# A change to a kernel

A Trainium2 kernel in Tile. Each change is traced through the code before it is run; then its result is given, and at the end why.

## The inputs

From the reference program:

~~~python
D_MODEL = 1024
BATCH = 1
SEQ = 1024
DEPTH = 2
DEC_BATCH = 8
DEC_SEQ = 8
PAST_LEN = 2048
PAGE_SIZE = 128
HEAD_DIM = 64
N_HEADS = 8
N_KV_HEADS = 2
GQA_GROUP = N_HEADS // N_KV_HEADS
D_ATTN = N_HEADS * HEAD_DIM
D_KV = N_KV_HEADS * HEAD_DIM
WINDOW = 128
BLOCK = 128
D_CONV = D_MODEL // 2
CONV_WIDTH = 31
POOL_WINDOWS = (2, 4, 8, 16)
N_POOL_GROUPS = len(POOL_WINDOWS)
POOL_GROUP_DIM = D_MODEL // N_POOL_GROUPS
POOL_BUF = max(POOL_WINDOWS) - 1
D_FF = -(-(8 * D_MODEL) // (3 * 256)) * 256
N_EVEN = (DEPTH + 1) // 2
N_ODD = DEPTH // 2
D_IN_EVEN = 2 * D_CONV + D_ATTN + 2 * D_KV
RMS_EPS = 1e-6
LN_EPS = 1e-5
NEG_INF = -1e30
kernel_name = 'hybrid_conv_swa_pool_decoder_step'
_drawn_inputs = setup_inputs
def setup_inputs(seed: int = 0) -> dict:
    key = jax.random.key(seed)
    ks = jax.random.split(key, 24)
    f32 = jnp.float32
    def nrm(k, shape, scale):
        return jax.random.normal(k, shape, f32) * scale
    win_buf = min(WINDOW, PAST_LEN)
    return {
        'x_prompt': nrm(ks[0], (BATCH, SEQ, D_MODEL), 1.0),
        'x_sample': nrm(ks[1], (DEC_BATCH, DEC_SEQ, D_MODEL), 1.0),
        'cache_conv': nrm(ks[2], (N_EVEN, DEC_BATCH, CONV_WIDTH - 1, D_CONV), 0.5),
        'cache_k': nrm(ks[3], (N_EVEN, DEC_BATCH, win_buf, N_KV_HEADS, HEAD_DIM), 1.0),
        'cache_v': nrm(ks[4], (N_EVEN, DEC_BATCH, win_buf, N_KV_HEADS, HEAD_DIM), 1.0),
        'state_pool': nrm(ks[5], (N_ODD, DEC_BATCH, POOL_BUF, D_MODEL), 1.0),
        'norm_mix': 1.0 + nrm(ks[6], (DEPTH, D_MODEL), 0.02),
        'norm_ffn': 1.0 + nrm(ks[7], (DEPTH, D_MODEL), 0.02),
        'w_in': nrm(ks[8], (N_EVEN, D_MODEL, D_IN_EVEN), D_MODEL ** -0.5),
        'q_norm': 1.0 + nrm(ks[9], (N_EVEN, HEAD_DIM), 0.02),
        'k_norm': 1.0 + nrm(ks[10], (N_EVEN, HEAD_DIM), 0.02),
        'sinks': nrm(ks[11], (N_EVEN, N_HEADS), 0.5),
        'w_dw': nrm(ks[12], (N_EVEN, CONV_WIDTH, D_CONV), CONV_WIDTH ** -0.5),
        'b_dw': nrm(ks[13], (N_EVEN, D_CONV), 0.02),
        'conv_norm_g': 1.0 + nrm(ks[14], (N_EVEN, D_CONV), 0.02),
        'conv_norm_b': nrm(ks[15], (N_EVEN, D_CONV), 0.02),
        'w_out': nrm(ks[16], (N_EVEN, D_CONV + D_ATTN, D_MODEL), (D_CONV + D_ATTN) ** -0.5),
        'w_pool': nrm(ks[17], (N_ODD, N_POOL_GROUPS, POOL_GROUP_DIM, POOL_GROUP_DIM), POOL_GROUP_DIM ** -0.5),
        'pool_scale': 1.0 + nrm(ks[18], (N_ODD, D_MODEL), 0.02),
        'w_gate': nrm(ks[19], (DEPTH, D_MODEL, D_FF), D_MODEL ** -0.5),
        'w_up': nrm(ks[20], (DEPTH, D_MODEL, D_FF), D_MODEL ** -0.5),
        'w_down': nrm(ks[21], (DEPTH, D_FF, D_MODEL), D_FF ** -0.5),
    }
def setup_inputs(seed=0):
    import zlib
    import numpy as np
    out = dict(_drawn_inputs(seed))
    spreads = {}
    factors = {'norm_ffn': 3.126,
     'q_norm': 25.55,
     'sinks': 165.458,
     'b_dw': 3.269,
     'conv_norm_g': 5.577,
     'conv_norm_b': 6.514,
     'pool_scale': 73.244}
    for name, (base, spread) in spreads.items():
        noise = np.random.default_rng([zlib.crc32(name.encode()), seed]).standard_normal(out[name].shape)
        drawn = base * np.exp(spread * noise) if base else spread * noise
        out[name] = __import__('jax').numpy.asarray(drawn.astype(out[name].dtype))
    for name, factor in factors.items():
        out[name] = (out[name] * factor).astype(out[name].dtype)
    return out
~~~

## The kernel

This version passes the check below. Parts that the changes do not touch are left out, as marked.

~~~python
from collections import deque
from contextlib import ExitStack
import numpy as np
import concourse.bass as bass
import concourse.tile as tile
from concourse import mybir
from concourse.masks import make_identity
F32 = mybir.dt.float32
F32R = mybir.dt.float32r
BF16 = mybir.dt.bfloat16
AF = mybir.ActivationFunctionType
ALU = mybir.AluOpType
AX = mybir.AxisListType
PSUM = bass.MemoryType.PSUM
P = 128
D = 1024
KT = D // P
SEQ = 1024
DEC = 8
NS = DEC * DEC
FF = 2816
FT = FF // P
CW = 31
HALO = CW - 1
CT = 4
HD = 64
NH = 8
WIN = 128
PB = 15
RMS_EPS = 1e-6
LN_EPS = 1e-5
NEG = -1e30
TW = 272
NC = 4
C0 = (0, 272, 544, 816)
PC = (272, 272, 272, 208)
HALF = (slice(0, 64), slice(64, 128))
IN_FIRST = ['a0', 'g0', 'k', 'a1', 'g1', 'v', 'q0', 'q1', 'q2', 'q3']
IN_FILL = ['a2', 'g2', 'a3', 'g3']
PRE = (False, False, True, True)
NT = 7
LAG = 4000.0
LEAD = 4
NP = FT // 2
PROD = ('B11', 'B21', 'T2', 'T1', 'T3', 'B22', 'T4')
PRM = {}
def _prm_layout():
    at = 0
    for name, n in (('norm_mix', 2 * KT), ('norm_ffn', 2 * KT), ('pool_scale', KT), ('w_dw', CT * CW), ('b_dw', CT),
                    ('cn_g', CT), ('cn_b', CT), ('qg', 1), ('kg', 1), ('sinks', NH), ('sink_rows', 1), ('rcnt', 4 * 16)):
        PRM[name] = at
        at += n
    return at
NPRM = _prm_layout()
def _units():
    u = [('in', n) for n in IN_FIRST + IN_FILL]
    u += [('out', k) for k in range(KT)]
    return u
UNITS = _units()
FFN = {}
# ... lines 61 to 64 left out
POOLW = len(UNITS) + len(FFN)
OUTW = POOLW + 2
def r32(ap):
    return ap.bitcast(F32)
class Paced:
    def __init__(self, engine, rate, fixed):
        self.engine, self.rate, self.fixed, self.t = engine, rate, fixed, 0.0
# ... lines 72 to 87 left out
class Weights:
    def __init__(self, nc, w_ap, raw_pool):
        self.nc, self.w, self.raw_pool = nc, w_ap, raw_pool
        self.slots = deque()
        self.loaded, self.next, self.ahead = deque(), 0, 1
        self.ready, self.todo, self.raws = deque(), deque(), {}
    def add_pool(self, pool, n, name):
        self.slots.extendleft((pool, f"{name}{i}") for i in range(n))
    def raw(self, i):
        t = self.raw_pool.tile([P, 1024], F32, tag="raw", name="raw")
        self.nc.sync.dma_start(out=t, in_=self.w[i])
        return t
    def slot(self):
        pool, nm = self.slots[0]
        self.slots.rotate(-1)
        hi = pool.tile([P, 1024], F32R, tag=nm + "h", name="whi")
        lo = pool.tile([P, 1024], F32R, tag=nm + "l", name="wlo")
        return hi, lo
    def load(self, convert=True):
        if self.next >= len(UNITS):
            return
# ... lines 109 to 114 left out
        def conv():
            self.S.activation(hi, raw, AF.Copy, scale=scale)
            if scale == 1.0:
                self.V.tensor_tensor(lo, raw, r32(hi), ALU.subtract)
            else:
                self.V.scalar_tensor_tensor(lo, raw, scale, r32(hi), ALU.mult, ALU.subtract)
# ... lines 121 to 123 left out
    def take(self, n):
        while len(self.loaded) < n + self.ahead and self.next < len(UNITS):
            self.load()
        return [self.loaded.popleft() for _ in range(n)]
    def split(self, src, n=1024):
        hi, lo = self.slot()
        self.S.activation(hi[:, :n], src[:, :n], AF.Copy)
        self.V.tensor_tensor(lo[:, :n], src[:, :n], r32(hi[:, :n]), ALU.subtract)
        self.ready.append((hi, lo))
    def gate_up(self, l, j):
        r = {}
        def get(n):
            if n not in r:
                r[n] = self.raw(FFN[l, j, n])
            return r[n]
        def sums():
            for n in ('A21', 'A22'):
                get(n)
            r['S1'] = self.sums.tile([P, 1024], F32, tag="S1", name="S1")
            self.V.tensor_tensor(r['S1'], r['A21'], r['A22'], ALU.add)
            self.V.tensor_tensor(r['A21'], r['A11'], r['A21'], ALU.subtract)
            self.V.tensor_tensor(r['A11'], r['S1'], r['A11'], ALU.subtract)
            self.split(r['A11'])
        def s4():
            self.V.tensor_tensor(r['A12'], r['A12'], r['A11'], ALU.subtract)
            self.split(r['A12'])
        return [lambda: self.split(get('A11')), lambda: self.split(get('A12')), sums, lambda: self.split(r['S1']),
                lambda: self.split(r['A21']), s4, lambda: self.split(r['A22'])]
    def down(self, l, j):
        return [lambda: self.split(self.raw(FFN[l, j, 'D0'])), lambda: self.split(self.raw(FFN[l, j, 'D1']))]
    def pool(self, g):
        def f():
            t = self.raw_pool.tile([P, 1024], F32, tag="raw", name="raw")
            self.nc.sync.dma_start(out=t[:, :512], in_=self.w[POOLW + g // 2][:, g % 2 * 512:g % 2 * 512 + 512])
            self.split(t, 512)
        return [f]
    def out(self, o):
        return [lambda: self.split(self.raw(OUTW + o))]
    def advance(self):
        while self.todo and len(self.ready) < LEAD:
            self.todo.popleft()()
    def get(self):
        if not self.ready:
            self.todo.popleft()()
        u = self.ready.popleft()
        self.advance()
        return u
def slot(pool, i, k, dtype=F32R):
    return pool.tile([P, k, 4 * TW // k], dtype, tag=f"x{i}", name=f"x{i}")
class Act:
    def __init__(self, pool, base):
        self.pool, self.base, self.t = pool, base, {}
    def pair(self, p):
        if p not in self.t:
            self.t[p] = tuple(slot(self.pool, self.base + 2 * p + i, 2) for i in range(2))
        return self.t[p]
    def whole(self, kt):
        return tuple(t[:, kt % 2, :] for t in self.pair(kt // 2))
    def __call__(self, kt, k):
        return tuple(t[:, kt % 2, k * TW:k * TW + TW] for t in self.pair(kt // 2))
def body(tc, I, O):
    with ExitStack() as ctx:
        ctx.enter_context(tc.manual_schedule(engines={mybir.EngineType.PE}))
        _body(ctx, tc, I, O)
def _body(ctx, tc, I, O):
    nc = tc.nc
    V, S, T, G = Paced(nc.vector, 1.04, 175), Paced(nc.scalar, 0.85, 190), Paced(nc.tensor, 0, 0), nc.gpsimd
    cp = ctx.enter_context(tc.tile_pool(name="const", bufs=1))
    xp = ctx.enter_context(tc.tile_pool(name="xp", bufs=1))
    tp = ctx.enter_context(tc.tile_pool(name="tp", bufs=1))
    wraw = ctx.enter_context(tc.tile_pool(name="wraw", bufs=4))
    wa = ctx.enter_context(tc.tile_pool(name="wa", bufs=1))
    ps_pool = tc.tile_pool(name="ps", bufs=8, space=PSUM)
    ps = ps_pool.__enter__()
    W = Weights(nc, I['w'], wraw)
    W.V, W.S = V, S
    W.add_pool(wa, 3, "wa")
    prm = cp.tile([P, NPRM], F32, name="prm")
    def pcol(name, i=0, n=1):
        return prm[:, PRM[name] + i:PRM[name] + i + n]
    spare = []
    def wide():
        return tp.tile([P, PB + 2 * TW + 1], F32, tag="t", bufs=NT, name="t")
    def both():
        return pair_of(wide())
    def pair_of(t):
        return t[:, :2 * TW].rearrange("p (c t) -> p c t", c=2)
    def tmp():
        if spare:
            return spare.pop()
        t = wide()
        spare.append(t[:, TW:2 * TW])
        return t[:, :TW]
    def small(n):
        return tp.tile([P, 8], F32, tag="sm", bufs=8, name="sm")[:, :n]
    def bank():
        return ps.tile([P, 512], F32, tag="ps", name="ps")
    def bank2():
        return pp.tile([P, 2, 512], F32, tag="pp", name="pp")[:, :, :TW]
    later, bg, bg1 = [], deque(), deque()
    def flush():
        todo, later[:] = list(later), []
        for f in todo:
            f()
        pump()
    def pump(slack=0.0):
        while (bg or bg1) and V.t < T.t + slack:
            (bg or bg1).popleft()()
        V.t = max(V.t, T.t - LAG)
    def mm3(out, pairs):
        n = len(pairs)
        for i, ((wh, wl), (xh, xl)) in enumerate(pairs):
            T.matmul(out=out, lhsT=wh, rhs=xh, start=i == 0, stop=False)
            T.matmul(out=out, lhsT=wh, rhs=xl, start=False, stop=False)
            T.matmul(out=out, lhsT=wl, rhs=xh, start=False, stop=i == n - 1)
        flush()
    def wcol(u, k):
        cs = slice(k * P, (k + 1) * P)
        return u[0][:, cs], u[1][:, cs]
    def split(dst, src):
        S.activation(dst[0], src, AF.Copy)
        V.tensor_tensor(dst[1], src, r32(dst[0]), ALU.subtract)
    def split_scaled(dst, src, g):
        S.activation(dst[0], src, AF.Identity, scale=g)
        V.scalar_tensor_tensor(dst[1], src, g, r32(dst[0]), ALU.mult, ALU.subtract)
    def rsqrt_of(r, p, e, then=None):
        r0 = wide()[:, :2 * TW]
        r0 = pair_of(r0) if len(r.shape) == 3 else r0[:, :TW]
        ev = (RMS_EPS, LN_EPS)[e]
        S.activation(r0, p, AF.Abs_reciprocal_sqrt, scale=-2.0, bias=eps[:, e:e + 1])
        S.activation(r, r0, AF.Square)
        def newton():
            V.scalar_tensor_tensor(r, p, -0.5 * ev, r, ALU.add, ALU.mult)
            V.scalar_tensor_tensor(r, r, 1.5, r0, ALU.add, ALU.mult)
            if then is not None:
                then()
        later.append(newton)
    RS, SQ = {}, {}
    def new_rs(h):
        RS[h] = tp.tile([P, 2, TW], F32, tag=f"rs{h}", bufs=1, name="rs")
    def feed(src, first, k=None):
        if first and not k:
            SQ[0] = tp.tile([P, 2, TW], F32, tag="ss", bufs=1, name="ss")
        dst = SQ[0] if k is None else SQ[0][:, k]
        if first:
            S.activation(dst, src, AF.Square)
        else:
            q = both() if k is None else tmp()
            S.activation(q, src, AF.Square)
            V.tensor_tensor(dst, dst, q, ALU.add)
    big = ctx.enter_context(tc.tile_pool(name="big", bufs=1))
    def large(i):
        return big.tile([P, 4, 2 * TW], F32, tag=f"g{i}", name=f"g{i}")
    ys = big.tile([P, CT, NS], F32, name="ys")
    conv = tc.tile_pool(name="conv", bufs=1, side="right")
    cvp = conv.__enter__()
    E = [cvp.tile([P, CT, HALO + 2 * TW], F32, name="ext"), large(1)]
    X = [Act(xp, 0), Act(xp, 8)]
    kv_pool = tc.tile_pool(name="kv", bufs=1)
    kvp = kv_pool.__enter__()
    kz = kvp.tile([P, 2, SEQ + NS], F32, name="kz")
    v_tok = kvp.tile([P, 9, P], F32, name="v_tok")
    v_rest = []
    x0_pool = tc.tile_pool(name="x0", bufs=1)
    x0p = x0_pool.__enter__()
    ones_d = cp.tile([P, P], F32, name="ones_d")
    V.memset(ones_d, -0.5 / D)
    eps = cp.tile([P, 2], F32, name="eps")
    V.memset(eps[:, 0:1], RMS_EPS)
    V.memset(eps[:, 1:2], LN_EPS)
    ones_h = cp.tile([P, P], F32, name="ones_h")
# ... lines 295 to 297 left out
    ident = cp.tile([P, P], F32, name="ident")
    make_identity(nc, ident)
    ones_v = cp.tile([P, P], F32, name="ones_v")
    V.memset(ones_v, -0.5 / 512)
    V.memset(E[0][:, :, 0:HALO], 0.0)
    x0h = [x0p.tile([P, KT, 2 * TW], F32, name=f"x0{h}") for h in range(2)]
# ... lines 304 to 313 left out
    G.memset(kz[0:HD, 1, :], 0.0)
    for kt in range(KT):
        if kt in (1, 4):
            w0.pop(0)()
        split_scaled(X[0](kt, 0), x0[0][:, kt, :], pcol('norm_mix', kt))
    def measure(c):
        if c % 2 == 0:
            new_rs(c // 2)
        rs, b = RS[c // 2][:, c % 2], bank()[:, :TW]
        if c == 0:
            T.matmul(out=b, lhsT=ones_d, rhs=SQ[0][:, 0], start=True, stop=True)
        else:
            for kt in range(KT):
                q = tmp()
                S.activation(q, x0[c][:, kt, :], AF.Square)
                T.matmul(out=b, lhsT=ones_d, rhs=q, start=kt == 0, stop=kt == KT - 1)
        rsqrt_of(rs, b, 0)
        def operands():
            for kt in range(KT):
                if PRE[c]:
                    V.tensor_tensor(x0[c][:, kt, :], x0[c][:, kt, :], rs, ALU.mult)
                split_scaled(X[c // 2](kt, c % 2), x0[c][:, kt, :], pcol('norm_mix', kt))
        if c:
            later.append(operands)
    def scaled(b, c):
        if PRE[c]:
            return b
        t = tmp()
        V.tensor_tensor(t, b, RS[c // 2][:, c % 2], ALU.mult)
        return t
    V.tensor_scalar(pcol('qg'), pcol('qg'), HD ** -0.5, None, ALU.mult)
    def conv_taps(ct, h):
        e, n, a = E[h][:, ct], (2 * TW, SEQ - 2 * TW)[h], []
        def tap(k):
            wk = pcol('w_dw', ct * CW + k)
            if k == CW - 1:
                a.append((cvp, tp)[h].tile([P, 2 * TW], F32, tag=f"ca{h}", bufs=1, name="ca")[:, :n])
                V.tensor_scalar(a[0], e[:, k:k + n], wk, pcol('b_dw', ct), ALU.mult, ALU.add)
            else:
                V.scalar_tensor_tensor(a[0] if k else e[:, 0:n], e[:, k:k + n], wk, a[0], ALU.mult, ALU.add)
            if h and k == 0:
                S.activation(e[:, n:n + NS], ys[:, ct], AF.Identity, bias=pcol('b_dw', ct))
        return [lambda k=k: tap(k) for k in reversed(range(CW))]
    def conv_sample(ct, es):
        w = pcol('w_dw', ct * CW, CW)
        def part(i):
            pr = wraw.tile([P, 1024], F32, tag="raw", name="raw")[:, :32 * CW]
            pr = pr.rearrange("p (t b k) -> p t b k", t=DEC, b=4)
            for t in range(DEC):
                V.tensor_tensor(pr[:, t], es[:, 4 * i:4 * i + 4, t:t + CW],
                                w.unsqueeze(1).broadcast_to([P, 4, CW]), ALU.mult)
            V.tensor_reduce(out=ys[:, ct].rearrange("p (i b t) -> p i t b", i=2, t=DEC)[:, i], in_=pr, axis=AX.X, op=ALU.add)
        return [lambda i=i: part(i) for i in range(2)]
    class Layer:
        def __init__(self, h):
            self.h = h
            e = [E[h][:, ct, 0:2 * TW] for ct in range(CT)]
            e2 = [pair_of(x) for x in e]
            mb = bank2()
            for ct in range(CT):
                for k in range(2):
                    T.matmul(out=mb[:, k], lhsT=ones_v, rhs=e2[ct][:, k], start=ct == 0, stop=ct == CT - 1)
            def center():
                sqs = []
                for ct in range(CT):
                    V.scalar_tensor_tensor(e2[ct], mb, 2.0, e2[ct], ALU.mult, ALU.add)
                    sq = both()
                    S.activation(sq, e2[ct], AF.Square)
                    sqs.append(sq)
                later.append(lambda: var(sqs))
            def var(sqs):
                vb = bank2()
                for ct in range(CT):
                    for k in range(2):
                        T.matmul(out=vb[:, k], lhsT=ones_v, rhs=sqs[ct][:, k], start=ct == 0, stop=ct == CT - 1)
                r = pair_of((cvp, tp)[h].tile([P, 2 * TW], F32, tag=f"ca{h}", bufs=1, name="ca"))
                rsqrt_of(r, vb, 1, lambda: out(r))
            def out(r):
                for ct in range(CT):
                    V.tensor_tensor(e2[ct], e2[ct], r, ALU.mult)
                    S.activation(e[ct], e[ct], AF.Silu, scale=pcol('cn_g', ct), bias=pcol('cn_b', ct))
            later.append(center)
    def conv_split(h, y):
        for p in range(2):
            split(y.pair(2 + p), E[h][:, 2 * p:2 * p + 2, 0:2 * TW])
    def project(u, c):
        b = bank()[:, :TW]
        mm3(b, [(wcol(u, k), X[c // 2](k, c % 2)) for k in range(KT)])
        return b
    class Glu:
        def __init__(self, ct):
            self.ct = ct
            self.es = cvp.tile([P, DEC, HALO + DEC], F32, tag="exts", bufs=2, name="exts")
            G.dma_start(out=self.es[:, :, 0:HALO], in_=I['cconv'][:, ct])
            self.u = W.take(2)
        def a(self, c):
            self.b = project(self.u[0], c)
        def g(self, c):
            b, bg_ = self.b, project(self.u[1], c)
            if self.ct == 0 and c == 0:
                measure(0)
            later.append(lambda: self.out(c, b, bg_))
        def out(self, c, b, bg_):
            ct, es, h, o = self.ct, self.es, c // 2, HALO + c % 2 * TW
            th = tmp()
            S.activation(th, scaled(bg_, c), AF.Tanh, scale=0.5)
            ar = scaled(b, c)
            pump(1300.0)
            V.scalar_tensor_tensor(E[h][:, ct, o:o + PC[c]], th[:, :PC[c]], 1.0, ar[:, :PC[c]], ALU.add, ALU.mult)
            if c == 1:
                S.activation(E[1][:, ct, 0:HALO], E[0][:, ct, 2 * TW:], AF.Copy)
                bg.extend(conv_taps(ct, 0))
            if c == NC - 1:
                V.scalar_tensor_tensor(es[:, :, HALO:], th[:, 208:272].rearrange("p (b t) -> p b t", b=DEC), 1.0,
                                       ar[:, 208:272].rearrange("p (b t) -> p b t", b=DEC), ALU.add, ALU.mult)
                bg.extend(conv_sample(ct, es))
                bg1.extend(conv_taps(ct, 1))
                G.dma_start(out=O['conv_p'][:, ct], in_=E[1][:, ct, SEQ - 2 * TW:SEQ - 2 * TW + HALO])
                G.dma_start(out=O['conv_s'][:, ct], in_=es[:, :, DEC:])
    def head_norm(b, c, dsts, g):
        us, sq = scaled(b, c), tmp()
        S.activation(sq, us, AF.Square)
        def fin():
            m = bank()[:, :TW]
            T.matmul(out=m, lhsT=ones_h, rhs=sq, start=True, stop=True)
            r = tmp()
            def out():
                for rows, dst in dsts:
                    V.scalar_tensor_tensor(dst, us[rows], g[rows], r[rows], ALU.mult, ALU.mult)
            rsqrt_of(r, m, 0, out)
        later.append(fin)
    def values(b, c):
        w, n = TW, 16 * c
        vt = kvp.tile([P, 48 + TW], F32, tag="vt", bufs=2, name="vt")
# ... lines 448 to 451 left out
        else:
            V.tensor_tensor(vt[:, n:n + w], b, RS[c // 2][:, c % 2], ALU.mult)
        v_rest.append(vt[:, 2 * P:2 * P + 16 * (c + 1)])
        if c == NC - 1:
            G.dma_start(out=O['v_p'], in_=vt[:, 128:256])
            G.dma_start(out=O['v_s'], in_=vt[:, 256:320])
        def fin():
            tb = bank()
            for j in range(2):
                T.transpose(out=tb[:, j * P:(j + 1) * P], in_=vt[:, j * P:(j + 1) * P], identity=ident)
            S.activation(v_tok[:, 2 * c:2 * c + 2, :], tb[:, :2 * P].rearrange("p (j d) -> p j d", d=P), AF.Copy)
            if c == NC - 1:
                tb = bank()
                T.transpose(out=tb[0:NS, 0:P], in_=vt[:, 256:320], identity=ident)
                S.activation(v_tok[0:NS, 8, :], tb[0:NS, 0:P], AF.Copy)
        later.append(fin)
    def heads(name, u, c):
        b = project(u, c)
        o = C0[c]
        if name == 'k':
            head_norm(b, c, [(HALF[kv], kz[HALF[kv], kv, o:o + TW]) for kv in range(2)], pcol('kg'))
        elif name == 'v':
            values(b, c)
        else:
            head_norm(b, c, [(slice(0, P), Q[c // 2][:, int(name[1]), c % 2 * TW:c % 2 * TW + TW])], pcol('qg'))
    gl = Glu(0)
    u, = W.take(1)
    for c in range(NC):
        gl.a(c)
        if c == 0:
            for kt in range(KT):
                feed(x0[0][:, kt, :], kt == 0, 0)
        gl.g(c)
        if c + 1 < NC:
            measure(c + 1)
        if c == 0:
            w0.pop(0)()
        heads('k', u, c)
    flush()
    x0_pool.__exit__(None, None, None)
    att = tc.tile_pool(name="att", bufs=1)
    ap = att.__enter__()
    Q = [ap.tile([P, 4, 2 * TW], F32, name="q0"), large(0)]
    q4 = ap.tile([P, 4, P], F32, name="q4")
    bias = ap.tile([P, NH, 2 * P], BF16, name="bias")
    bias_s = ap.tile([P, 4, 192], BF16, name="bias_s")
    for i in range(2):
        bt = ap.tile([P, 4, 256], F32, tag="P", bufs=2, name="P")
        nc.sync.dma_start(out=bt, in_=I['bias'][:, 4 * i:4 * i + 4])
        S.activation(bias[:, 4 * i:4 * i + 4], bt, AF.Copy)
    bt = ap.tile([P, 4, 256], F32, tag="P", bufs=2, name="P")
    nc.sync.dma_start(out=bt[:, :, :192], in_=I['bias_s'])
    S.activation(bias_s, bt[:, :, :192], AF.Copy)
    qbd = ap.tile([P, DEC, 2, 32], F32, name="qbd")
    G.memset(qbd, 0.0)
    for name in IN_FIRST[3:]:
        if name[0] == 'a':
            gl = Glu(int(name[1]))
            for c in range(NC):
                gl.a(c)
                gl.g(c)
        elif name[0] != 'g':
            u, = W.take(1)
            for c in range(NC):
                heads(name, u, c)
    def q_block(n):
        o = n * P - 2 * TW
        if n < 4:
            return Q[0][:, :, n * P:(n + 1) * P]
        return q4 if n == 4 else Q[1][:, :, o:o + P]
    fill = deque()
    for ct in (2, 3):
        gl = []
        def open_glu(ct=ct, gl=gl):
            gl.append(Glu(ct))
        for c in range(NC):
            def fa(c=c, gl=gl, open_glu=open_glu):
                if not gl:
                    open_glu()
                gl[0].a(c)
            fill.append(fa)
            fill.append(lambda c=c, gl=gl: gl[0].g(c))
    def filler():
        if fill:
            fill.popleft()()
        else:
            flush()
    G.dma_start(out=O['k_old'], in_=I['ck_nat'])
    G.dma_start(out=O['v_old'], in_=I['cv_nat'])
    ck = ap.tile([P, DEC, P], F32, tag="P", bufs=2, name="P")
    nc.sync.dma_start(out=ck, in_=I['ck'])
    cv = ap.tile([P, DEC, P], F32, tag="PT", bufs=2, name="PT")
    nc.sync.dma_start(out=cv, in_=I['cv'])
    filler()
    filler()
    S.activation(q4[:, :, 0:32], Q[0][:, :, 4 * P:2 * TW], AF.Copy)
    S.activation(q4[:, :, 32:P], Q[1][:, :, 0:96], AF.Copy)
    k_new = ap.tile([P, P], F32, name="k_new")
    for kv, rows in enumerate(HALF):
        G.dma_start(out=O['k_p'][rows], in_=kz[rows, kv, SEQ - P:SEQ])
        G.dma_start(out=O['k_s'][rows], in_=kz[rows, kv, SEQ:])
# ... lines 553 to 562 left out
        def over():
            V.tensor_tensor(den, den, es_, ALU.add)
            V.reciprocal(den, den)
            for g in range(n):
                S.activation(pt[:, g, :w], pt[:, g, :w], AF.Identity, scale=den[:, g:g + 1])
# ... lines 568 to 572 left out
    p_s = ap.tile([P, 4, 192], F32, tag="P", bufs=2, name="P")
# ... lines 574 to 579 left out
        T.matmul(out=b[:, P:2 * P], lhsT=qbd[:, 2 * t:2 * t + 2].rearrange("p b v r -> p (b v r)"), rhs=k_new,
                 start=True, stop=True)
        V.tensor_tensor_reduce(out=p_s[:, t, 0:192], in0=b[:, 0:192], in1=bias_s[:, t, :], scale=1.0, scalar=pcol('sink_rows'),
                               op0=ALU.add, op1=ALU.max, accum_out=m_s[:, t:t + 1])
    softmax(p_s, m_s, pcol('sink_rows').broadcast_to([P, 4]), 4, 192)
    filler()
    pts = ap.tile([P, 2, 512], F32, tag="PT", bufs=2, name="PT")
    tb, tb2 = bank(), bank()
    for t in range(4):
        T.transpose(out=tb[:, t * P:(t + 1) * P], in_=p_s[:, t, 0:P], identity=ident)
        T.transpose(out=tb2[0:NS, t * P:(t + 1) * P], in_=p_s[:, t, P:192], identity=ident)
    S.activation(pts[:, 0, :], tb, AF.Copy)
    V.tensor_copy(pts[0:NS, 1, :], tb2[0:NS, :])
    def sample_out():
        av = bank()
        for b in range(DEC):
            T.matmul(out=av[:, b * 64:b * 64 + 64], lhsT=cv[:, b, :], rhs=pts[:, 0, b * 64:b * 64 + 64], start=b == 0,
                     stop=False, skip_group_check=True)
        T.matmul(out=av, lhsT=v_tok[0:NS, 8, :], rhs=pts[0:NS, 1, :], start=False, stop=True, skip_group_check=True)
        for kv in range(2):
            rows = slice(kv * HD, kv * HD + HD)
            src = av[rows, :].rearrange("p (b v g t) -> p v g b t", b=DEC, v=2, g=4)[:, kv]
            dst = q_s[rows].rearrange("p g (b t) -> p g b t", b=DEC)
            for g in range(4):
                S.activation(dst[:, g], src[:, g], AF.Copy)
    steps = [(n, gp) for n in range(8) for gp in range(2)]
    probs, pts_of, avs = {}, {}, {}
    def scores(i):
        n, gp = steps[i]
        nk = P if n == 0 else 2 * P
        pt = probs[i] = ap.tile([P, 4, 256], F32, tag="P", bufs=2, name="P")
        m = small(4)
        for gi in range(2):
            g = 2 * gp + gi
            b = bank().rearrange("p (v k) -> p v k", v=2)
            T.matmul(out=b[:, :, :nk], lhsT=q_block(n)[:, g], rhs=kz[:, :, (n + 1) * P - nk:(n + 1) * P],
                     start=True, stop=True)
            for kv in range(2):
                V.tensor_tensor_reduce(out=pt[:, 2 * gi + kv, :nk], in0=b[:, kv, :nk], in1=bias[:, 2 * g + kv, 256 - nk:],
                                       scale=1.0, scalar=pcol('sinks', 2 * g + kv), op0=ALU.add, op1=ALU.max,
                                       accum_out=m[:, 2 * gi + kv:2 * gi + kv + 1])
        softmax(pt, m, pcol('sinks', gp * 4, 4), 4, nk)
    def turn(i):
        n, gp = steps[i]
        pt = probs.pop(i)
        ptt = pts_of[i] = ap.tile([P, 2, 2, 2, P], F32, tag="PT", bufs=2, name="PT")
        for j in range(1 if n == 0 else 2):
            tb = bank()
            for x in range(4):
                T.transpose(out=tb[:, x * P:(x + 1) * P], in_=pt[:, x, j * P:(j + 1) * P], identity=ident)
            S.activation(ptt[:, j], tb.rearrange("p (g v q) -> p v g q", g=2, v=2), AF.Copy)
    def values_out(i):
# ... lines 632 to 636 left out
        for j in range(nh):
            for kv, rows in enumerate(HALF):
                T.matmul(out=av[rows, gp * 256:gp * 256 + 256], lhsT=v_tok[:, n + 1 - nh + j, rows],
                         rhs=ptt[:, j, kv].rearrange("p g q -> p (g q)"), start=j == 0, stop=j == nh - 1,
                         skip_group_check=True)
        if gp == 1:
            av = av.rearrange("p (g q) -> p g q", g=4)
            if n == 4:
                S.activation(Q[0][:, :, 4 * P:2 * TW], av[:, :, 0:32], AF.Copy)
                S.activation(Q[1][:, :, 0:96], av[:, :, 32:P], AF.Copy)
            else:
                S.activation(q_block(n), av, AF.Copy)
    scores(0)
    filler()
    sample_out()
    scores(1)
    def attn_split(h, y):
        for p in range(2):
            split(y.pair(p), Q[h][:, 2 * p:2 * p + 2, :])
    for i in range(16):
        if i != 15:
            filler()
        if i == 13:
            Y = Act(xp, 0)
            attn_split(0, Y)
        turn(i)
        if i + 2 < 16:
            scores(i + 2)
        values_out(i)
    while fill:
        filler()
    att.__exit__(None, None, None)
    kv_pool.__exit__(None, None, None)
    ps_pool.__exit__(None, None, None)
    pp = ctx.enter_context(tc.tile_pool(name="pp", bufs=4, space=PSUM))
    rp = ctx.enter_context(tc.tile_pool(name="res", bufs=1))
    wb = ctx.enter_context(tc.tile_pool(name="wb", bufs=1))
    W.add_pool(wb, 3, "wb")
    W.ahead = 2
    res = [[rp.tile([P, 4, 2 * TW], F32, name=f"res{i}") for i in range(2)], None]
    def rt(h, o):
        return res[h][o // 4][:, o % 4]
    for i in range(2):
        nc.sync.dma_start(out=res[0][i], in_=I['x0'][:, 4 * i:4 * i + 4])
    def finish(h, k=None):
        if not k:
            new_rs(h)
        b = bank2()
        for i in range(2) if k is None else (k,):
            T.matmul(out=b[:, i], lhsT=ones_d, rhs=SQ[0][:, i], start=True, stop=True)
        rsqrt_of(RS[h] if k is None else RS[h][:, k], b if k is None else b[:, k], 0)
    def operands(h, goff):
        x, n = {}, {}
        def value(m, i):
            n[m] = slot(xp, i, 4, F32)
            return n[m]
        def norm(m, i, k, q):
            value(m, i)
            for j in range(4):
                kt = 4 * q + j
                V.scalar_tensor_tensor(n[m][:, j], pair_of(rt(h, kt))[:, k], pcol('norm_ffn', goff + kt), RS[h][:, k],
                                       ALU.mult, ALU.mult)
        def cut(m, i):
            x[m] = slot(xp, i, 4), slot(xp, i + 1, 4)
            split(x[m], n[m])
        def diff(m, a, b, i):
            out = n[i] if i in n else value(m, i)
            V.tensor_tensor(out, n[a], n[b], ALU.subtract)
            n[m] = out
        def job(f, *a):
            return lambda: f(*a)
        first = [job(norm, 'B11', 0, 0, 0), job(cut, 'B11', 2), job(norm, 'B21', 14, 0, 1), job(cut, 'B21', 4)]
        rest = [job(norm, 'B12', 1, 1, 0), job(diff, 'T1', 'B12', 'B11', 12), job(norm, 'B22', 10, 1, 1),
                job(diff, 'T2', 'B22', 'T1', 13), job(cut, 'T2', 6), job(cut, 'T1', 8), job(diff, 'T4', 'B21', 'T2', 0),
                job(diff, 'T3', 'B22', 'B12', 'B12'), job(cut, 'B22', 12), job(cut, 'T3', 10), job(cut, 'T4', 14)]
        return x, deque(first), deque(rest)
    ua = W.take(4)
    for o in range(KT):
        b = bank2()
        for k in range(2):
            mm3(b[:, k], [(wcol(u, o), Y(j, k)) for j, u in enumerate(ua)])
        V.tensor_tensor(pair_of(rt(0, o)), b, pair_of(rt(0, o)), ALU.add)
        if o == 1:
            while bg:
                bg.popleft()()
            later.append(lambda: Layer(0))
    W.ahead = 0
    uc = W.take(4)
    while later:
        flush()
    conv_split(0, Y)
    build = deque()
    for k in range(2):
        for o in range(KT):
            b = bank2()
            mm3(b[:, k], [(wcol(u, o), Y(4 + j, k)) for j, u in enumerate(uc)])
            r = pair_of(rt(0, o))[:, k]
            V.tensor_tensor(r, b[:, k], r, ALU.add)
            feed(r, o == 0, k)
            if k and o in (0, 1):
                if o:
                    flush()
                else:
                    finish(0, 0)
            elif k and build:
                build.popleft()()
            if k and o == 1:
                X, build, rest = operands(0, 0)
    build.extend(rest)
    finish(0, 1)
    flush()
    while build:
        build.popleft()()
    conv.__exit__(None, None, None)
    hp = ctx.enter_context(tc.tile_pool(name="h", bufs=1, side="right"))
    W.sums = hp
    hist = [hp.tile([P, 16 + PB + TW], F32, name=f"hist{i}") for i in range(2)]
# ... lines 754 to 756 left out
    halo = hp.tile([P, KT, PB], F32, name="halo")
    V.memset(halo, 0.0)
    def product(out, w, x, s, start, stop):
        for kt in range(4):
            wh, wl = (t[:, s * 512 + kt * P:s * 512 + kt * P + P] for t in w)
            xh, xl = (t[:, kt, :] for t in x)
            T.matmul(out=out, lhsT=wh, rhs=xh, start=start and kt == 0, stop=False, skip_group_check=True)
            T.matmul(out=out, lhsT=wh, rhs=xl, start=False, stop=False, skip_group_check=True)
            T.matmul(out=out, lhsT=wl, rhs=xh, start=False, stop=stop and kt == 3, skip_group_check=True)
    def gate_up(x):
        h = [[hp.tile([P, 2, TW], F32R, tag="h" + n, bufs=4, name="h" + n) for n in 'hl'] for _ in range(2)]
        def keep(src):
            t = both()
            S.activation(t, src, AF.Copy)
            return t
        def act(f, k, src, kept):
            if kept is None:
                g = both()
                S.activation(g[:, 0], src[:, 0], AF.Silu)
                V.tensor_tensor(g[:, 0], src[:, 1], g[:, 0], ALU.mult)
            else:
                g = kept
                V.tensor_tensor(g, src, g, ALU.add)
                S.activation(g[:, 0], g[:, 0], AF.Silu)
                V.tensor_tensor(g[:, 0], g[:, 0], g[:, 1], ALU.mult)
            split((h[k][0][:, f, :], h[k][1][:, f, :]), g[:, 0])
        def step(i, dst=None):
            w = W.get()
            start = dst is None
            if start:
                dst = bank2()
            for s in range(2):
                product(dst[:, s], w, x[PROD[i]], s, start, True)
            flush()
            return dst
        a = step(0)
# ... lines 793 to 804 left out
        act(1, 0, a, None)
        flush()
        return h
    def down(half, h, after=None, beside=()):
        for d in range(2):
            w = W.get()
            for o in range(4):
                b = bank2()
                for k in range(2):
                    for f in range(2):
# ... lines 815 to 819 left out
                oo = 4 * d + o
                r = pair_of(rt(half, oo))
                V.tensor_tensor(r, b, r, ALU.add)
                if after is not None:
                    after(half, oo)
                if beside:
                    beside.popleft()()
                flush()
    def project_out(half, y):
        for o in range(KT):
            w, b = W.get(), bank2()
            for k in range(2):
                mm3(b[:, k], [(wcol(w, j), y(j, k)) for j in range(KT)])
            r = pair_of(rt(half, o))
            V.tensor_tensor(r, b, r, ALU.add)
            feed_res(half, o)
    def feed_res(half, o):
        feed(pair_of(rt(half, o)), o == 0)
    def sums(e, g, n):
        cur, wd = e, 1
        for lev in range(g + 1):
            lo = PB - (2 ** (g + 1) - 2 * wd)
            nx = wide()[:, :DEC * (PB + n)].rearrange("p (b t) -> p b t", b=DEC)
            V.tensor_tensor(nx[:, :, lo:], cur[:, :, lo:], cur[:, :, lo - wd:PB + n - wd], ALU.add)
            cur, wd = nx, 2 * wd
        return cur, 1.0 / wd
    def pool_in(c, g):
        x = slot(xp, c % 2, 4)
        r, n = RS[c // 2][:, c % 2], PC[c]
        for k in range(2):
            kt = 2 * g + k
            gain, src = pcol('norm_mix', KT + kt), pair_of(rt(c // 2, kt))[:, c % 2]
            e, d = ext[k], tmp()
            S.activation(e[:, 0:PB], halo[:, kt, :], AF.Copy)
            V.scalar_tensor_tensor(e[:, PB:PB + n], src[:, :n], gain, r[:, :n], ALU.mult, ALU.mult)
            S.activation(halo[:, kt, :], e[:, n:n + PB], AF.Copy)
            s, inv = wide(), 0.5 / 2 ** g
            w = 2 * 2 ** g
            if g == 0:
                V.tensor_tensor(s[:, PB:PB + n], e[:, PB:PB + n], e[:, PB - 1:PB - 1 + n], ALU.add)
            else:
                V.tensor_tensor_scan(s[:, 0:PB + n], e[:, 0:PB + n], hist[k][:, 16 - w:16 - w + PB + n], 0.0,
                                     ALU.add, ALU.subtract)
            V.scalar_tensor_tensor(d[:, 0:n], s[:, PB:PB + n], inv, e[:, PB:PB + n], ALU.mult, ALU.subtract)
            if c == 0:
                t = hp.tile([P, 16], F32, tag="s16", bufs=2, name="s16")
                V.tensor_tensor(t, s[:, PB:PB + 16], pcol('rcnt', 16 * g, 16), ALU.mult)
                V.tensor_tensor(d[:, 0:16], t, e[:, PB:PB + 16], ALU.subtract)
            if c == NC - 1:
                es = wide()[:, :DEC * (PB + DEC)].rearrange("p (b t) -> p b t", b=DEC)
                G.dma_start(out=es[:, :, 0:PB], in_=I['spool'][:, kt])
                V.scalar_tensor_tensor(es[:, :, PB:], src[:, n:].rearrange("p (b t) -> p b t", b=DEC), gain,
                                       r[:, n:].rearrange("p (b t) -> p b t", b=DEC), ALU.mult, ALU.mult)
                s, inv = sums(es, g, DEC)
                V.scalar_tensor_tensor(d[:, n:].rearrange("p (b t) -> p b t", b=DEC), s[:, :, PB:], inv,
                                       es[:, :, PB:], ALU.mult, ALU.subtract)
                G.dma_start(out=O['pool_s'][:, kt], in_=es[:, :, DEC:])
            split((x[:, k, :], x[:, 2 + k, :]), d)
        if c == NC - 1 and g == 3:
            G.dma_start(out=O['pool_p'], in_=halo)
        return x
    def pool_mix(half, g, xs, w):
        for o in range(2):
            b = bank2()
            for c, x in enumerate(xs):
                for k in range(2):
                    cs = slice((k * 2 + o) * P, (k * 2 + o + 1) * P)
                    T.matmul(out=b[:, c], lhsT=w[0][:, cs], rhs=x[:, k, :], start=k == 0, stop=False)
                    T.matmul(out=b[:, c], lhsT=w[0][:, cs], rhs=x[:, 2 + k, :], start=False, stop=False)
                    T.matmul(out=b[:, c], lhsT=w[1][:, cs], rhs=x[:, k, :], start=False, stop=k == 1)
            oo = 2 * g + o
            r = pair_of(rt(half, oo))
            V.scalar_tensor_tensor(r, b, pcol('pool_scale', oo), r, ALU.mult, ALU.add)
            feed_res(half, oo)
    def emit_y(h, o):
        if o % 2 == 1:
            nc.sync.dma_start(out=O[f'y{h}'][:, o - 1:o + 1, :], in_=res[h][o // 4][:, o % 4 - 1:o % 4 + 1])
    POOL_AT = {2: 0, 4: 1, 6: 2, 8: 3}
    def plan(l, pooled, mixed=False):
        for j in range(NP):
            W.todo.extend(W.gate_up(l, j))
            if j == NP - 1 and mixed:
                for o in range(KT):
                    W.todo.extend(W.out(o))
            if j:
                W.todo.extend(W.down(l, j - 1))
            if pooled and j in POOL_AT:
                W.todo.extend(W.pool(POOL_AT[j]))
        W.todo.extend(W.down(l, NP - 1))
    def half_pass(l, half, x, pooled, after, following, mixed=False):
        last, ds = None, None
        steps = deque()
        for j in range(NP):
            if pooled is not None and j == 1:
                finish(pooled)
                flush()
            if pooled is not None and j in POOL_AT:
                ds = [pool_in(c, POOL_AT[j]) for c in (2 * pooled, 2 * pooled + 1)]
            if mixed and j == NP - 2:
                while bg1:
                    bg1.popleft()()
                later.append(lambda: Layer(1))
            h = gate_up(x)
            if j == NP - 1 and mixed:
                while later:
                    flush()
                y = Act(xp, 0)
                attn_split(1, y)
                conv_split(1, y)
                res[1] = [large(0), large(1)]
                for i in range(2):
                    nc.sync.dma_start(out=res[1][i], in_=I['x1'][:, 4 * i:4 * i + 4])
                project_out(1, y)
            if j == NP - 1 and following is not None:
                nx, *parts = operands(*following)
                for p in parts:
                    steps.extend(p)
                if mixed:
                    steps.extendleft([flush, lambda: finish(1)])
            if j:
                down(half, last, beside=steps)
            if pooled is not None and j in POOL_AT:
                pool_mix(pooled, POOL_AT[j], ds, W.get())
            if pooled is not None and j == NP - 2:
                finish(pooled)
                flush()
            last = h
        down(half, last, after, beside=steps)
        while steps:
            steps.popleft()()
        return nx if following is not None else None
    plan(0, False, True)
    plan(0, True)
    plan(1, True)
    plan(1, False)
    W.advance()
    X = half_pass(0, 0, X, None, feed_res, (1, 0), mixed=True)
    X = half_pass(0, 1, X, 0, feed_res, (0, KT))
    X = half_pass(1, 0, X, 1, emit_y, (1, KT))
    half_pass(1, 1, X, None, emit_y, None)
_OUT = {'conv_p': (P, CT, HALO), 'conv_s': (P, CT, DEC, HALO), 'k_p': (P, P), 'v_p': (P, P), 'k_s': (P, NS), 'v_s': (P, NS),
        'k_old': (DEC, 120, P), 'v_old': (DEC, 120, P), 'pool_p': (P, KT, PB), 'pool_s': (P, KT, DEC, PB),
        'y0': (P, KT, 2 * TW), 'y1': (P, KT, 2 * TW)}
def layout(inp):
    f = np.float32
    A = {}
# ... lines 966 to 969 left out
    def kcols(w):
        return w.reshape(KT, P, P).transpose(1, 0, 2).reshape(P, KT * P)
# ... lines 972 to 975 left out
    for u in UNITS:
        if u[0] == 'in':
            n = u[1]
            if n[0] == 'a':
                w = w_in[:, int(n[1]) * P:int(n[1]) * P + P]
            elif n[0] == 'g':
                w = w_in[:, 512 + int(n[1]) * P:512 + int(n[1]) * P + P]
            elif n[0] == 'q':
                j = int(n[1])
                w = np.concatenate([w_in[:, 1024 + j * HD:1024 + (j + 1) * HD], w_in[:, 1024 + (4 + j) * HD:1024 + (5 + j) * HD]], 1)
            elif n == 'k':
                w = w_in[:, 1536:1664]
            else:
                w = w_in[:, 1664:1792]
            units.append(kcols(w))
        elif u[0] == 'out':
            k = u[1]
            units.append(heads[:, k].reshape(P, D) if k < 4 else w_out[(k - 4) * P:(k - 3) * P])
    for l in range(2):
        wg, wu, wd = inp['w_gate'][l], inp['w_up'][l], inp['w_down'][l]
# ... lines 996 to 1001 left out
    for u in range(2):
        w = inp['w_pool'][0][2 * u:2 * u + 2]
        units.append(w.reshape(2, 2, P, 256).transpose(2, 0, 1, 3).reshape(P, 1024))
    rows = [heads[:, k].reshape(P, D) for k in range(4)] + [w_out[k * P:(k + 1) * P] for k in range(4)]
    units += [np.concatenate([r[:, o * P:(o + 1) * P] for r in rows], 1) for o in range(KT)]
    A['w'] = np.stack(units)
    def cols(v):
        return v.reshape(-1, P).T
    prm = np.zeros((P, NPRM), f)
    def put(name, a):
        prm[:, PRM[name]:PRM[name] + a.shape[1]] = a
# ... lines 1013 to 1019 left out
    put('qg', np.tile(inp['q_norm'][0], 2)[:, None])
    put('kg', np.tile(inp['k_norm'][0], 2)[:, None])
    put('sinks', np.tile(inp['sinks'][0].reshape(2, 4).T.reshape(1, NH), (P, 1)))
    put('sink_rows', np.tile(np.repeat(inp['sinks'][0], DEC), 2)[:, None])
    pos = np.arange(16)
    put('rcnt', np.tile(np.concatenate([1.0 / np.minimum(w, pos + 1) for w in (2, 4, 8, 16)]).astype(f)[None], (P, 1)))
# ... lines 1026 to 1055 left out
    def kv_s(old, new):
        new = new.T.reshape(DEC, DEC, P)
        return c(np.concatenate([old, new], 1).reshape(1, DEC, WIN, 2, HD))
# ... lines 1059 to 1065 left out
def kernel(**inputs):
    import concourse.bacc as bacc
    from concourse.bass_utils import run_bass_kernel_spmd
    arrays = layout({k: np.asarray(v) for k, v in inputs.items()})
    nc = bacc.Bacc("TRN2", target_bir_lowering=False, num_devices=1, dynamic_dma_scratch_size=2048)
    ins = {k: nc.dram_tensor(k, a.shape, F32, kind="ExternalInput").ap() for k, a in arrays.items()}
    outs = {k: nc.dram_tensor("o_" + k, s, F32, kind="ExternalOutput").ap() for k, s in _OUT.items()}
    with tile.TileContext(nc) as tc:
        body(tc, ins, outs)
    r = run_bass_kernel_spmd(nc, [arrays], core_ids=[0])
    return unlayout({k: r.results[0]["o_" + k] for k in _OUT})
~~~

## The check

Each version is built for the chip and then run in the instruction-level simulator with its race detector on. The run must end, and the outputs must be finite and agree with the reference within bounds. A version can fail by a data race, a semaphore race, a deadlock, NaN or inf, wrong values, a read of memory that it has not written, or a refusal by the build. The simulator fills memory that was never written with NaN and refuses most reads of bytes that still belong to an earlier tile. Tile gives a tile its slot at its first write; tiles of one tag take their slots in the order in which the code first writes them, while other ready work may be reordered; a deadlock over slots is found when the kernel is built.

## Change 1, to the kernel above

~~~diff
--- before.py
+++ after.py
@@ -220,14 +220,14 @@
         return ps.tile([P, 512], F32, tag="ps", name="ps")
     def bank2():
         return pp.tile([P, 2, 512], F32, tag="pp", name="pp")[:, :, :TW]
-    later, bg, bg1 = [], deque(), deque()
+    later, bg, bg1, hold = [], deque(), deque(), []
     def flush():
         todo, later[:] = list(later), []
         for f in todo:
             f()
         pump()
     def pump(slack=0.0):
-        while (bg or bg1) and V.t < T.t + slack:
+        while (bg or bg1 and not hold) and V.t < T.t + slack:
             (bg or bg1).popleft()()
         V.t = max(V.t, T.t - LAG)
     def mm3(out, pairs):
@@ -369,10 +369,19 @@
             self.h = h
             e = [E[h][:, ct, 0:2 * TW] for ct in range(CT)]
             e2 = [pair_of(x) for x in e]
-            mb = bank2()
-            for ct in range(CT):
-                for k in range(2):
-                    T.matmul(out=mb[:, k], lhsT=ones_v, rhs=e2[ct][:, k], start=ct == 0, stop=ct == CT - 1)
+            def mean(src):
+                if h:
+                    a = both()
+                    V.tensor_tensor(a, src[0], src[1], ALU.add)
+                    for x in src[2:]:
+                        V.tensor_tensor(a, a, x, ALU.add)
+                    src = [a]
+                b = bank2()
+                for i, x in enumerate(src):
+                    for k in range(2):
+                        T.matmul(out=b[:, k], lhsT=ones_v, rhs=x[:, k], start=i == 0, stop=i == len(src) - 1)
+                return b
+            mb = mean(e2)
             def center():
                 sqs = []
                 for ct in range(CT):
@@ -382,10 +391,7 @@
                     sqs.append(sq)
                 later.append(lambda: var(sqs))
             def var(sqs):
-                vb = bank2()
-                for ct in range(CT):
-                    for k in range(2):
-                        T.matmul(out=vb[:, k], lhsT=ones_v, rhs=sqs[ct][:, k], start=ct == 0, stop=ct == CT - 1)
+                vb = mean(sqs)
                 r = pair_of((cvp, tp)[h].tile([P, 2 * TW], F32, tag=f"ca{h}", bufs=1, name="ca"))
                 rsqrt_of(r, vb, 1, lambda: out(r))
             def out(r):
@@ -486,6 +492,7 @@
             measure(c + 1)
         if c == 0:
             w0.pop(0)()
+    for c in range(NC):
         heads('k', u, c)
     flush()
     x0_pool.__exit__(None, None, None)
@@ -654,7 +661,7 @@
         for p in range(2):
             split(y.pair(p), Q[h][:, 2 * p:2 * p + 2, :])
     for i in range(16):
-        if i != 15:
+        if i not in (2, 6, 10, 15):
             filler()
         if i == 13:
             Y = Act(xp, 0)
@@ -710,6 +717,7 @@
                 job(diff, 'T2', 'B22', 'T1', 13), job(cut, 'T2', 6), job(cut, 'T1', 8), job(diff, 'T4', 'B21', 'T2', 0),
                 job(diff, 'T3', 'B22', 'B12', 'B12'), job(cut, 'B22', 12), job(cut, 'T3', 10), job(cut, 'T4', 14)]
         return x, deque(first), deque(rest)
+    hold.append(True)
     ua = W.take(4)
     for o in range(KT):
         b = bank2()
@@ -843,6 +851,12 @@
             V.tensor_tensor(nx[:, :, lo:], cur[:, :, lo:], cur[:, :, lo - wd:PB + n - wd], ALU.add)
             cur, wd = nx, 2 * wd
         return cur, 1.0 / wd
+    es2 = {}
+    def history(g):
+        t = tp.tile([P, 2 * TW], F32, tag="ca1", bufs=1, name="es")[:, :2 * DEC * (PB + DEC)]
+        es2[g] = t.rearrange("p (k b t) -> p k b t", k=2, b=DEC)
+        for k in range(2):
+            G.dma_start(out=es2[g][:, k, :, 0:PB], in_=I['spool'][:, 2 * g + k])
     def pool_in(c, g):
         x = slot(xp, c % 2, 4)
         r, n = RS[c // 2][:, c % 2], PC[c]
@@ -866,8 +880,7 @@
                 V.tensor_tensor(t, s[:, PB:PB + 16], pcol('rcnt', 16 * g, 16), ALU.mult)
                 V.tensor_tensor(d[:, 0:16], t, e[:, PB:PB + 16], ALU.subtract)
             if c == NC - 1:
-                es = wide()[:, :DEC * (PB + DEC)].rearrange("p (b t) -> p b t", b=DEC)
-                G.dma_start(out=es[:, :, 0:PB], in_=I['spool'][:, kt])
+                es = es2[g][:, k]
                 V.scalar_tensor_tensor(es[:, :, PB:], src[:, n:].rearrange("p (b t) -> p b t", b=DEC), gain,
                                        r[:, n:].rearrange("p (b t) -> p b t", b=DEC), ALU.mult, ALU.mult)
                 s, inv = sums(es, g, DEC)
@@ -892,7 +905,9 @@
             V.scalar_tensor_tensor(r, b, pcol('pool_scale', oo), r, ALU.mult, ALU.add)
             feed_res(half, oo)
     def emit_y(h, o):
-        if o % 2 == 1:
+        if h and o > 3:
+            nc.sync.dma_start(out=O[f'y{h}'][:, o, :], in_=rt(h, o))
+        elif o % 2 == 1:
             nc.sync.dma_start(out=O[f'y{h}'][:, o - 1:o + 1, :], in_=res[h][o // 4][:, o % 4 - 1:o % 4 + 1])
     POOL_AT = {2: 0, 4: 1, 6: 2, 8: 3}
     def plan(l, pooled, mixed=False):
@@ -913,6 +928,8 @@
             if pooled is not None and j == 1:
                 finish(pooled)
                 flush()
+            if pooled == 1 and j + 1 in POOL_AT:
+                history(POOL_AT[j + 1])
             if pooled is not None and j in POOL_AT:
                 ds = [pool_in(c, POOL_AT[j]) for c in (2 * pooled, 2 * pooled + 1)]
             if mixed and j == NP - 2:
@@ -948,6 +965,7 @@
         while steps:
             steps.popleft()()
         return nx if following is not None else None
+    hold.clear()
     plan(0, False, True)
     plan(0, True)
     plan(1, True)
~~~

### Trace

1. Diff, hunk by hunk.
 - `hold = []`, and `pump` loops on `bg or bg1 and not hold`: gates the second-half conv taps.
 - `Layer.mean`: for `h == 1`, VectorE adds four operands into one `both()` tile (tag `t`, 7 buffers), then two matmuls into one `bank2()`.
 - `vb = mean(sqs)`: the same for the variance.
 - A new `for c in range(NC):` ahead of `heads('k', u, c)`: takes the k projection out of the first chunk loop. This touches `X`, `later` and `bank()`.
 - `if i not in (2, 6, 10, 15)`: three fewer `filler()` calls in the attention loop.
 - `hold.append(True)` before the output projection, `hold.clear()` before the plans.
 - `es2`, `history(g)`: a `[P, 544]` tile of tag `ca1`, filled by GpSimd DMA; `pool_in` uses it for `es`.
 - `emit_y`: single-row output DMAs for `h` set and `o > 3`.
 - `history(POOL_AT[j + 1])` in `half_pass` for `pooled == 1`.

2. `hold`. Python reads the condition as `bg or (bg1 and not hold)`. With `bg` empty, `bg1` full and `hold` set, the loop stops. With `bg` full it pops `bg`, because the body is `(bg or bg1).popleft()()`. Could held taps be lost or outlive their memory? The drain `while bg1: bg1.popleft()()` at `j == NP - 2` precedes `Layer(1)`. After `conv.__exit__` these taps touch `E[1]` (`large(1)`), `ys` (in `big`), `prm` and `ca1` in `tp`; none is in `cvp`. `conv_sample`, which does use `cvp`, sits in `bg`, drained at `o == 1`. Those two drains cover it.

3. `mean` at `h == 1`. `src[0]` and `src[1]` are `[P, 2, 272]` fp32 views and `a` has that shape; `b[:, k]` takes `a[:, k]`, 272 fp32 in one bank. With one source, `start` and `stop` are both true. Multiplying the sum by `ones_v` equals summing four products. VectorE on two SBUF inputs starting at partition 0 is legal.
 Slots of tag `t`: at the first trip `a` alone is added; in `var`, four `sqs` plus `a` make five, and `r0` follows once the `sqs` have had their last reads. Could kept tiles of `gate_up`, or a half held in `spare`, push this past seven? Part of `gate_up` is left out, so that count is not formed. Nothing printed shows an excess.

4. The moved `heads('k')`. The old body of one trip was `gl.a(c)`, `gl.g(c)`, `measure(c + 1)`, then `heads('k', u, c)`. Question: which line ran the closures that `measure` queues?
 `measure(c + 1)` emits its matmuls and calls `rsqrt_of`, which ends in `later.append(newton)`. Then come `def operands()` and `if c: later.append(operands)`. `operands` is the only printed writer of `X[c // 2](kt, c % 2)` for c = 1, 2, 3; the start-up loop writes only `X[0](kt, 0)`. A queued closure runs in `flush()`. `mm3` emits all its matmuls first and calls `flush()` as its last line.
 Old trip: `heads('k', u, 0)` goes `project` → `mm3` on `X[0](k, 0)` → `flush()`, running `newton` and `operands` for chunk 1. Only afterwards did `gl.a(1)` read `X[0](k, 1)`.

5. The new order by hand.
 c = 0: `gl.a(0)` reads `X[0](k, 0)`, which is written. The squares are fed. `gl.g(0)` projects, flushes, calls `measure(0)` (queues `newton`) and queues `out`. `measure(1)` queues `newton` and `operands(1)`. `w0.pop(0)()` runs; its definition is left out, so whether it flushes cannot be read.
 c = 1: `gl.a(1)` calls `project(self.u[0], 1)`, whose list is `X[0](k, 1)` for k = 0..7: columns 272:544 of the hi and lo tiles. Its 24 matmuls are emitted, then `flush()` runs `operands(1)`. With no flush in the `w0` closure, the columns are read before their write.
 c = 2, clear of that unseen line: `gl.g(1)` flushes before `measure(2)` is called. `measure(2)` queues `operands(2)`. The pop is under `if c == 0`, so nothing else runs in the trip. The next statement is `gl.a(2)`, whose `mm3` reads `X[1](k, 0)`. `Act.pair` creates those `xp` tiles at that very call; no instruction has written them.
 c = 3 repeats this on columns 272:544 of `X[1]`, with `operands(3)` still in `later`.

6. Does anything else flush in between? `pump` sits inside `flush` and `Glu.out` and pops only `bg` and `bg1`, never `later`. `W.take` is not called in the loop. `T` is a `Paced` object built from an engine, a rate and a fixed cost; its `__getattr__` is left out, but it is given no handle on `later`. `measure` itself never calls `flush`. Can Tile repair the order? Its dependencies follow the traced accesses, so the later `split_scaled` becomes a write after the read, and PE is under `manual_schedule`. The stationary weights are present; the moving operand is not. This is certain on every schedule.

7. Attention fillers. `fill` holds 2 × 4 × 2 = 16 entries. Four printed calls precede the loop, and the loop now makes 12; `while fill: filler()` takes any remainder. `scores(2)` is issued at i = 0 and the filler at i = 1 flushes before `turn(2)`, so skipping i = 2 costs no flush there; 6 and 10 likewise. Where `softmax` queues its tail is left out.

8. `history`. Each `es2[g]` uses 2 × 8 × 23 = 368 of 544 columns. For `pooled == 1` it runs at j = 1, 3, 5, 7, filling g = 0..3; `pool_in` reads them at j = 2, 4, 6, 8 with c = 3. DMA fills 0:15 and the `scalar_tensor_tensor` writes 15:23, so all 23 are written before `sums`. One buffer suffices because g's last read precedes the next call. `Layer(1)` has finished with `ca1` two passes earlier.

9. `emit_y`. For h = 1, o = 1 and 3 send pairs and o = 4..7 send single `[P, 544]` rows: eight rows, each once. For h = 0 the pairs remain.

10. Weighing. Steps 2, 7, 8 and 9 show no fault, and step 3 leaves only an unformable count. Steps 4 to 6 give a certain one: the removed `flush()` of the interleaved k projection was what wrote the next chunk's operands, so `gl.a(2)`, and on the printed lines `gl.a(1)` before it, multiplies bytes nobody has written. A build complaint or a stall over a tile first touched by a read is possible, as is NaN further on, but the cause met first is the unwritten read. The forecast is failure by such a read.

Verdict before the run: it reads memory that it has not written, or goes out of bounds (chance of passing: 4 in 100).

### Result

The version read memory that it had not written, or went out of bounds.

~~~text
RuntimeError: Attempt to read data for sbuf tensor x0_143 (id: 28) accessed memory that's uninitialized
~~~

## Trying a fix

Steps 4 to 6 found it: `x0_143` is likely the `x0` tile of `X[0]`, whose chunk 1 columns `gl.a(1)` reads while `operands` waits in `later`. A `flush()` must follow each `measure(c + 1)`. `out` of the last filler likewise stays queued past `ps_pool.__exit__`; a second `flush()` runs it.

~~~diff
--- before.py
+++ after.py
@@ -493,4 +493,6 @@
         if c == 0:
             w0.pop(0)()
+        if c + 1 < NC:
+            flush()
     for c in range(NC):
         heads('k', u, c)
@@ -673,4 +675,5 @@
     while fill:
         filler()
+    flush()
     att.__exit__(None, None, None)
     kv_pool.__exit__(None, None, None)
~~~

Each chunk's operands are now emitted before `gl.a(c + 1)`, in the order the old k projection gave, and the k projections still follow the loop. The last chunk's `out` is flushed by the first of them. No new tile is made. What remains is the uncounted use of tag `t` in `mean`, the `ca1` tile of `history`, and slot order around the left-out lines; these could hide a stall, but none shows in print. Chance of passing: 86 in 100.

The patched version passed the check.

The run confirms that the first `flush()` issues the operands before `gl.a(c + 1)`; the patched version was not run on a chip. It cures the fault and keeps the later k loop, but no k matmuls now stand between `measure(c + 1)` and its closures. The second `flush()` rests on counting printed `filler()` calls.

## Why change 1 failed

The rule comes from the stated check: a version can fail by a read of memory that it has not written, and here the matmul's read of its moving operand is such a read. In Tile a dependency follows the order in which the code issues the accesses, so a write still waiting in `later` cannot protect a read issued before it.

Before the change, the `flush()` that ends the `mm3` of `heads('k', u, c)` issued `operands` of chunk c + 1 before `gl.a(c + 1)` read them; the change moved that call behind the loop.

A chip would be harmed too (not run): by the code, the matmul precedes the write and would multiply whatever the bytes held.

The trace in hindsight. The forecast of the trace was right. Steps 4 to 6 decided it.

Step 5 rested partly on a left-out line, the `w0.pop(0)()` closure, and so secured its finding at `gl.a(2)`. The message bears on that doubt: chunk 2 would begin with a tile of `X[1]`, tags from `x8`, and the message names none of them. So the failure is likely met at `gl.a(1)`, and that closure did not run `operands` in time.

Step 3's count of tag `t` and step 7's `softmax` tail stayed open on left-out lines; the patched version keeps both and passes.

Step 7 counted the fillers but did not ask what the last one leaves queued. By the printed calls the 16 entries are used up at i = 14, and its `out` then waits beyond the closing of the pools. The patched version flushes there.

To carry over. When a call is moved out of a loop whose writers are queued closures, list what its internal `flush()` used to run, and check that each queued write is still issued before the next trip's read.
